# A change to a kernel

A Trainium2 kernel in raw Bass. Each change is traced through the code before it is run; then its result is given, and at the end why.

## The inputs

From the reference program:

~~~python
D_MODEL = 1024
BATCH = 1
SEQ = 128
DEPTH = 2
DEC_BATCH = 1
DEC_SEQ = 512
PAST_LEN = 128
GRID_W = 64
RET_HEADS = 4
RET_DK = 128
RET_DV = 256
RET_QK_W = RET_HEADS * RET_DK
RET_V_W = RET_HEADS * RET_DV
RET_CHUNK = 128
NA_HEADS = 8
NA_DH = 64
NA_W = NA_HEADS * NA_DH
NA_WIN_H = 8
NA_WIN_W = 16
Q_BLOCK = 128
D_FF = -(-8 * D_MODEL // (3 * 256)) * 256
ROPE_BASE = 10000.0
EPS = 1e-6
IN_WIDTHS = (RET_QK_W, RET_QK_W, RET_V_W, RET_V_W, NA_W, NA_W, NA_W)
IN_WIDTH = sum(IN_WIDTHS)
kernel_name = 'hybrid_retention_natten_diffusion_step'
_drawn_inputs = setup_inputs
def setup_inputs(seed: int = 0) -> dict:
    key = jax.random.key(seed)
    ks = jax.random.split(key, 24)
    f32 = jnp.float32
    nrm = lambda k, shape, s: jax.random.normal(k, shape, f32) * s
    gamma0 = 1.0 - 2.0 ** (-5.0 - np.arange(RET_HEADS, dtype=np.float32))
    logit0 = jnp.asarray(np.log(gamma0 / (1.0 - gamma0)), f32)
    return {
        'x_prompt': nrm(ks[0], (BATCH, SEQ, D_MODEL), 1.0),
        'x_sample': nrm(ks[1], (DEC_BATCH, DEC_SEQ, D_MODEL), 1.0),
        'cache_na_k': nrm(ks[2], (DEC_BATCH, DEPTH, PAST_LEN, NA_HEADS, NA_DH), 1.0),
        'cache_na_v': nrm(ks[3], (DEC_BATCH, DEPTH, PAST_LEN, NA_HEADS, NA_DH), 1.0),
        'state_ret': nrm(ks[4], (DEC_BATCH, DEPTH, 2, RET_HEADS, RET_DK, RET_DV), 0.5),
        'c': nrm(ks[5], (DEC_BATCH, D_MODEL), 1.0),
        'c_ctx': nrm(ks[6], (D_MODEL,), 1.0),
        'w_ada': nrm(ks[7], (DEPTH, D_MODEL, 6 * D_MODEL), 0.5 * D_MODEL ** -0.5),
        'b_ada': nrm(ks[8], (DEPTH, 6 * D_MODEL), 0.01),
        'norm_pre_mix': 1.0 + nrm(ks[9], (DEPTH, D_MODEL), 0.05),
        'norm_post_mix': 1.0 + nrm(ks[10], (DEPTH, D_MODEL), 0.05),
        'norm_pre_ffn': 1.0 + nrm(ks[11], (DEPTH, D_MODEL), 0.05),
        'norm_post_ffn': 1.0 + nrm(ks[12], (DEPTH, D_MODEL), 0.05),
        'w_in': nrm(ks[13], (DEPTH, D_MODEL, IN_WIDTH), D_MODEL ** -0.5),
        'ret_decay_logit': logit0[None, None, :] + nrm(ks[14], (DEPTH, 2, RET_HEADS), 0.1),
        'ret_gn_gain': 1.0 + nrm(ks[15], (DEPTH, RET_V_W), 0.05),
        'na_rpb': nrm(ks[16], (DEPTH, NA_HEADS, 2 * NA_WIN_H - 1, 2 * NA_WIN_W - 1), 0.02),
        'w_ret_out': nrm(ks[17], (DEPTH, RET_V_W, D_MODEL), RET_V_W ** -0.5),
        'w_na_out': nrm(ks[18], (DEPTH, NA_W, D_MODEL), NA_W ** -0.5),
        'w_gate': nrm(ks[19], (DEPTH, D_MODEL, 2 * D_MODEL), D_MODEL ** -0.5),
        'w_o': nrm(ks[20], (DEPTH, D_MODEL, D_MODEL), D_MODEL ** -0.5),
        'w_ffn_gate': nrm(ks[21], (DEPTH, D_MODEL, D_FF), D_MODEL ** -0.5),
        'w_ffn_up': nrm(ks[22], (DEPTH, D_MODEL, D_FF), D_MODEL ** -0.5),
        'w_ffn_down': nrm(ks[23], (DEPTH, D_FF, D_MODEL), D_FF ** -0.5),
    }
def setup_inputs(seed=0):
    import zlib
    import numpy as np
    out = dict(_drawn_inputs(seed))
    spreads = {}
    factors = {'norm_post_ffn': 2.787, 'na_rpb': 45.981}
    for name, (base, spread) in spreads.items():
        noise = np.random.default_rng([zlib.crc32(name.encode()), seed]).standard_normal(out[name].shape)
        drawn = base * np.exp(spread * noise) if base else spread * noise
        out[name] = __import__('jax').numpy.asarray(drawn.astype(out[name].dtype))
    for name, factor in factors.items():
        out[name] = (out[name] * factor).astype(out[name].dtype)
    return out
~~~

## The kernel

This version passes the check below. Parts that the changes do not touch are left out, as marked.

~~~python
from contextlib import ExitStack
import numpy as np
import concourse.bass as bass
from concourse import mybir
P = 128
D = 1024
KD = D // P
NS, NP_ = 512, 128
T = NS + NP_
HALF = T // 2
DEPTH = 2
RH, DV = 4, 256
# ... lines 13 to 21 left out
TILES = T // P
CUT = 3 * P
# ... lines 24 to 40 left out
BLOCKS = [(0, 2, 0), (0, 3, 1), (1, 3, 1), (2, 2, 2)]
# ... lines 42 to 44 left out
BIASW = 1280
# ... lines 46 to 51 left out
        self.step, self.count = step, 0
    def add(self, n=1):
        self.count += n * self.step
    def value(self, more=0):
        return self.count + more * self.step
class Units(Tally):
    def __init__(self, eng, tiles, ready, free):
        super().__init__()
        self.eng, self.tiles, self.ready, self.free = eng, tiles, ready, free
# ... lines 61 to 68 left out
    def get(self):
        self.eng.wait_ge(self.ready, self.count + 1)
        return self.tile()
    def release(self, instruction):
        instruction.then_inc(self.free[self.count % 2], 1)
        self.add()
    def wait_released(self, back):
        self.eng.wait_ge(self.free[(self.count - back) % 2], (self.count - back) // 2 + 1)
def build(nc, x_in, w_main, w_ada, params, decay, state_in, ctx_k, ctx_v, biases, cvec,
# ... lines 78 to 80 left out
    with ctx:
# ... lines 82 to 85 left out
        def at(name, shape, offset, dt=F32):
            return nc.alloc_sbuf_tensor_at(name, shape, dt, offset=arena0 + offset)
        def fixed(name, shape, dt=F32):
            n = int(np.prod(shape[1:])) * (2 if dt == F16 else 4)
            t = at(name, shape, top[0], dt)
            top[0] += -(-n // 32) * 32
            return t
        def sem(name):
            return ctx.enter_context(nc.semaphore(name))
        hmh = fixed("hmh", [P, KD, T], F32R)
        hml = fixed("hml", [P, KD, T], F32R)
        wl_at = top[0]
        wl = [fixed(f"wl{s}", [P, SLAB], F32R) for s in range(RING)]
        raw = [at(f"raw{s}", [P, SLAB], wl_at + s * SLAB * 4) for s in range(RING)]
        wh = [fixed(f"wh{s}", [P, SLAB], F32R) for s in range(RING)]
        csb = fixed("csb", [P, 2, D])
        rope = fixed("rope", [P, 2, NS])
        rel = fixed("rel", [P, RELW], F16)
        pos = fixed("pos", [P, 2, NS], F16)
# ... lines 105 to 110 stand in the diff
        nlg = fixed("nlg", [P, NL])
        lt = fixed("lt", [P, 6, NL])
        zh = fixed("zh", [P, 2])
        mod = fixed("mod", [P, DEPTH, 6 * KD, 2])
        am1 = fixed("am1", [P, DEPTH, KD, 2])
        am2 = fixed("am2", [P, DEPTH, KD, 2])
        gm1 = fixed("gm1", [P, DEPTH, KD, 2])
        gm2 = fixed("gm2", [P, DEPTH, KD, 2])
        epsc = fixed("epsc", [P, 1])
        flag = fixed("flag", [P, 1])
        flag_a = fixed("flag_a", [P, 1])
# ... lines 122 to 125 left out
        Z = top[0]
# ... lines 127 to 135 left out
        B = KD * T * 4
        merged = at("merged", [P, KD, T], Z)
        mix = at("mix", [P, TILES, D], Z)
        x = at("x", [P, TILES, D], Z + B)
        yret = at("yret", [P, KD, T], Z + B)
        r0 = Map(0)
        qs = r0("qs", [P, T]); ks = r0("ks", [P, T])
        kz_at = r0.p - Z
        qsw = r0("qsw", [P, NS]); ksw = r0("ksw", [P, NS])
        sg = r0("sg", [P, 2, T]); st = r0("st", [P, 2, DV]); xf = r0("xf", [P, 2, NS])
        assert r0.p <= Z + B, r0.p - Z - B
        r1 = Map(2 * B)
# ... lines 148 to 154 stand in the diff
        y = r1("y", [P, 2, T])
# ... lines 156 to 163 stand in the diff
        yrh = m0("yrh", [P, KD, T], F32R); yrl = m0("yrl", [P, KD, T], F32R)
        gate = m0("gate", [P, 4, T])
        n0 = Map(B)
# ... lines 167 to 170 left out
        gate_at = n0.p - Z
# ... lines 172 to 178 left out
        bias = [n0(f"bias{i}", [P, BIASW]) for i in range(2)]
# ... lines 180 to 219 left out
        sc = [ctx.enter_context(nc.psum_tensor(f"sc{i}", [P, 512], F32)) for i in range(2)]
        tp = [ctx.enter_context(nc.psum_tensor(f"tp{i}", [P, 512], F32)) for i in range(2)]
        def sems(names):
            return [sem(n) for n in names.split()]
# ... lines 224 to 226 left out
        unit_ready = sem("unit_ready")
        unit_free = [sem(f"unit_free{i}") for i in range(2)]
        unit_hi, const_in, cv_load, const_set, ada_done, cs_ready, mod_ready = sems("unit_hi const_in cv_load const_set ada_done cs_ready mod_ready")
# ... lines 230 to 240 stand in the diff
        bias_ready, lin_ready, lin_hi, av_half, av_free = sems("bias_ready lin_ready lin_hi av_half av_free")
        lin_free = [sem(f"lin_free{i}") for i in range(2)]
        nsc_ready, s_ready, e_ready, r_ready, d_ready, t_ready = sems("nsc_ready s_ready e_ready r_ready d_ready t_ready")
        pt_hi, pt_ready, pt_done = sems("pt_hi pt_ready pt_done")
        nkst_ready, nvst_ready, nv_saved, y_saved = sems("nkst_ready nvst_ready nv_saved y_saved")
        nk_saved = [sem(f"nk_saved{i}") for i in range(2)]
        hid_hi, hid_ready = sems("hid_hi hid_ready")
        block = ctx.enter_context(nc.Block())
        def f32(ap):
            return ap.bitcast(F32)
        def halves(ap):
            return ap.rearrange("p (a b) -> p a b", a=2)
# ... lines 253 to 282 left out
        def _(pe):
            U = Units(pe, unit, unit_ready, unit_free)
            slabs, heads, lins, downs, tiles = (Tally() for _ in range(5))
# ... lines 286 to 289 left out
            def linear(w, acts, chunks, wait_chunk=None):
                u = U.take()
                for k in range(chunks):
# ... lines 293 to 299 left out
                    for h in range(2):
                        mm = pe.matmul(u[:, h, 0:n], a[1], xs[h][0], start=False, stop=z)
                U.give(mm)
            def slab(cols):
# ... lines 304 to 306 left out
                hi, lo = (t[slot[i]][:, :].rearrange("p (k n) -> p k n", n=cols) for t in (wh, wl))
                return lambda k, c=0: (hi[:, k, c:c + P], lo[:, k, c:c + P]), hi, lo
            def slab_over(n=1):
                slab_done.extend([(unit_ready, U.count)] * n)
            def column(wait_chunk=None):
# ... lines 312 to 320 stand in the diff
                        for k in range(KD):
                            a = [m[:, k, t * P:(t + 1) * P] for m in (hmh, hml)]
                            hi, lo = parts[k // 4]
                            mm = product(out, a, (hi[:, k % 4, :], lo[:, k % 4, :]), k == 0, k == KD - 1)
                    U.give(mm)
                slab_over(2)
            def turn_tile():
                i = tiles.count
# ... lines 329 to 331 left out
                of = xu[:, i, :] if i < TILES else xs[i % 2][:, :]
                for c in range(KD):
                    mm = pe.transpose(banks(i)[c // 4][:, c % 4 * P:(c % 4 + 1) * P], of[:, c * P:(c + 1) * P], ident[:, :])
                mm.then_inc(tr_ready, 1)
                tiles.add()
            def first_columns(norm, tile_3, tile_4):
# ... lines 338 to 353 left out
                for n, (u, w) in enumerate(units):
                    for k in range(KD):
                        if n == 0 and k == 0:
                            pe.wait_ge(hm_ready, norm * TILES + TILES)
                        mm = product(u[:, 1, 0:T - CUT], w(k), [t[:, k, CUT:T] for t in (hmh, hml)], k == 0, k == KD - 1)
                    mm.then_inc(unit_ready, 1)
                    slab_done.append((unit_ready, U.count - 1 + n))
            pe.wait_ge(const_set, 2)
            pe.wait_ge(const_in, CONSTS)
# ... lines 363 to 392 stand in the diff
                        if i >= 2:
                            pe.wait_ge(p_full, heads.count * 5 + i - 1)
                        n = NS if i < 4 else P
# ... lines 396 to 405 left out
                    pe.wait_ge(s0_ready, heads.count + 1)
                    pe.wait_ge(qd_ready, heads.count + 1)
                    for c in range(2):
                        u = U.take()
                        cols = slice(c * P, (c + 1) * P)
                        for i in range(4):
                            if c == 0:
                                pe.wait_ge(p_ready, heads.count * 5 + i + 1)
                            product(u[:, 0, :], (vh[:, i, cols], vl[:, i, cols]),
# ... lines 415 to 418 left out
                        if c == 0:
                            pe.wait_ge(p_ready, heads.count * 5 + 5)
                        U.give(product(u[:, 1, 0:P], (vh[:, 4, cols], vl[:, 4, cols]),
                                       (ph[:, 4 * NS:], pl[:, 4 * NS:]), True, True))
# ... lines 423 to 435 stand in the diff
                    column()
                    column()
                    for n in range(4):
                        w, _, _ = slab(P)
                        linear(w, (yrh, yrl), KD,
                               (lambda k: pe.wait_ge(yr_ready, l * KD + k + 1)) if j == 0 and n == 0 else None)
                        slab_over()
# ... lines 443 to 449 stand in the diff
                        w, _, _ = slab(P)
                        for h in range(2):
                            bank = lins.count % 2
                            pe.wait_ge(lin_free[bank], lins.count // 2)
                            for k in range(KD):
                                mm = product(lin[:, bank, 0:HALF], w(k), [t[:, k, h * HALF:(h + 1) * HALF] for t in (hmh, hml)],
                                             k == 0, k == KD - 1)
                                if k == KD - 1:
                                    mm.then_inc(lin_ready, 1)
# ... lines 459 to 462 left out
                def score(g):
# ... lines 464 to 471 left out
                    if j < 4:
                        first, tiles, _ = BLOCKS[j]
# ... lines 474 to 476 left out
                        mm = product(sc[g % 2][:, n:n + P], q, [t[rows, p, :] for t in (ckh, ckl)], True, True)
                    else:
                        mm = product(sc[g % 2][:, 0:P], [t[rows, NS:T] for t in (nqh, nql)],
                                     [t[rows, NS:T] for t in (nkh, nkl)], True, True)
                    mm.then_inc(nsc_ready, 1)
                def turn(g):
# ... lines 483 to 486 left out
                    tiles = [BLOCKS[j][0] + i for i in range(BLOCKS[j][1])] + ["ctx"] if j < 4 else [4]
                    for i, t in enumerate(tiles):
                        to = PLACE[j][t] if j < 4 else 0
                        mm = pe.transpose(tp[g % 2][:, to * P:(to + 1) * P], s[:, g % 2, i * P:(i + 1) * P], ident[:, :])
                    mm.then_inc(t_ready, 1)
                def weigh(head, group):
# ... lines 493 to 508 left out
                    for i, (val, out, hi, lo) in enumerate(parts):
                        pe.matmul(out, val, hi, start=i == 0, stop=False)
                        mm = pe.matmul(out, val, lo, start=False, stop=i == len(parts) - 1)
                    mm.then_inc(pt_done, 1)
# ... lines 513 to 553 left out
                for t in range(TILES):
                    u = U.take()
                    cols = slice(t * P, (t + 1) * P)
                    for k in range(KD):
# ... lines 558 to 562 left out
                        hi, lo = parts[k]
                        for h in range(2):
                            ns = slice(h * 512, h * 512 + 512)
                            mm = product(u[:, h, :], (mh[:, k, cols], ml[:, k, cols]), (hi[:, 0, ns], lo[:, 0, ns]),
# ... lines 567 to 572 left out
                def down_tile(u, b, t, weights, first, last):
                    for n in range(2):
                        hi, lo = weights[n]
                        for k in range(2):
                            mm = product(u[:, n, :], [m[:, b % 2, k, t * P:(t + 1) * P] for m in (hidh, hidl)],
# ... lines 578 to 628 left out
        def _(g):
# ... lines 630 to 644 left out
            for l in range(DEPTH):
# ... lines 646 to 661 left out
                for head in range(2 * NPAIR):
                    if head >= 2:
                        g.wait_ge(s_ready, l * STEPS + (head - 1) * 5)
                    g.dma_start(bias[head % 2][:, :], biases[l * 2 * NPAIR + head]).then_inc(bias_in[head % 2], 16)
# ... lines 666 to 678 left out
                if l == 0:
                    g.wait_ge(gm_ready, 1)
                    for n, of in enumerate((gm1, gm2)):
                        for i in range(2):
                            g.dma_start(g_rows[0, n, i].rearrange("(c p) -> p c", p=P), of[:, 0, :, i], allow_slow_non_contiguous=True).then_inc(rows_out, 16)
# ... lines 684 to 686 left out
                if l:
                    g.wait_ge(x_saved, l * 16)
                g.dma_start(x[:, :, :], x_keep if l else x_in).then_inc(x_back, 16)
                g.wait_ge(hm_ready, (2 * l + 1) * TILES)
                if l == 0:
                    modulation(ADA)
                    g.wait_ge(gm_ready, 2)
                    for n, of in enumerate((gm1, gm2)):
                        for i in range(2):
                            g.dma_start(g_rows[1, n, i].rearrange("(c p) -> p c", p=P), of[:, 1, :, i], allow_slow_non_contiguous=True).then_inc(rows_out, 16)
# ... lines 697 to 702 left out
            g.wait_ge(st_saved, 16 * DEPTH * RH)
# ... lines 704 to 708 left out
        def _(act):
            U = Units(act, unit, unit_ready, unit_free)
            slabs, heads, lins, squares, tiles, hids = (Tally() for _ in range(6))
            def split(n=1):
                for _ in range(n):
                    i = slabs.count
                    if i < SLABS:
                        act.wait_ge(w_in[slot[i]], turn_of[i] * 16)
                        act.activation(wh[slot[i]][:, :], raw[slot[i]][:, :], ACT.Copy).then_inc(w_hi[slot[i]], 1)
                        slabs.add()
            def hi_of_unit(out, view, scale=1.0):
                act.activation(out, view, ACT.Copy, scale=scale).then_inc(unit_hi, 1)
            def root(of, spare, ss, rt, t):
                act.activation(spare, of, ACT.Square, accum_out=ss[:, t:t + 1]).then_inc(ss_ready, 1)
                squares.add()
                act.wait_ge(ss_ready, squares.count)
                act.activation(rt[:, t:t + 1], ss[:, t:t + 1], ACT.Sqrt, bias=epsc[:, 0:1], scale=1.0 / D).then_inc(rt_ready, 1)
            def modulated(t, scale, shift):
                i = tiles.count
# ... lines 728 to 730 left out
                for c in range(KD):
                    a = act.activation(zs[:, c, :], banks(i)[c // 4][:, c % 4 * P:(c % 4 + 1) * P], ACT.Identity,
                                       scale=scale[:, c, n:n + 1], bias=shift[:, c, n:n + 1])
                a.then_inc(tr_free, 1)
# ... lines 735 to 747 stand in the diff
            act.wait_ge(const_in, CONSTS)
            act.wait_ge(lg_z, 1)
            act.activation(lt[:, 0, :], lt[:, 1, :], ACT.Exp, scale=-1.0).then_inc(lg_e, 1)
            act.wait_ge(x_back, 16)
# ... lines 752 to 761 left out
            for c in range(KD):
                act.wait_ge(z_ready, c + 1)
                act.activation(hmh[:, c, :], xt[:, c, :], ACT.Copy).then_inc(zh_ready, 1)
            for l in range(DEPTH):
                for h in range(RH):
                    act.wait_ge(dst_ready, heads.count + 1)
                    if heads.count:
                        act.wait_ge(p_full, heads.count * 5)
# ... lines 770 to 776 left out
                    for n, (to, sw, scale) in enumerate(((qs, qsw, 1.0), (ks, ksw, K_SCALE))):
                        u = U.get()
                        for of, part in whole(u, to[:, :], l and h == 0):
                            a = act.activation(part, of, ACT.Copy, scale=scale)
                        U.release(a)
                        split()
# ... lines 783 to 790 stand in the diff
                    act.wait_ge(qd_full, heads.count + 1)
# ... lines 792 to 804 stand in the diff
                    for d in range(2):
                        act.activation(kz[:, d, :], tp[0][:, 0:P], ACT.Copy, scale=zh[:, d:d + 1])
                    act.drain()
                    act.activation(kzh[:, :, :], kz[:, :, :], ACT.Copy).then_inc(kz_hi, 1)
                    def p_split(i):
                        act.wait_ge(p_full, heads.count * 5 + i + 1)
                        n = NS if i < 4 else P
                        act.activation(ph[:, i * NS:i * NS + n], pst[:, i % 2, 0:n], ACT.Copy).then_inc(p_hi, 1)
                    def gate_c(c):
                        u = U.get()
# ... lines 815 to 823 left out
                    split()
                    for c in range(2):
                        u = U.get()
# ... lines 827 to 833 stand in the diff
                    heads.add()
                def high_parts(of):
                    for c in of:
                        act.activation(yrh[:, c, :], yret[:, c, :], ACT.Copy).then_inc(yr_hi, 1)
                for j in range(2):
                    for c in range(4):
# ... lines 840 to 847 stand in the diff
                    if j == 0:
                        act.wait_ge(yret_ready, heads.count)
                        high_parts(range(6, KD))
                    act.drain()
# ... lines 852 to 854 left out
                def keys_of_context(p, view):
                    act.wait_ge(nk_saved[p % 2], p // 2 * 16)
                    act.activation(nkst[:, p % 2, :], view, ACT.Copy).then_inc(nkst_ready, 1)
# ... lines 858 to 864 left out
                for n in range(2):
# ... lines 866 to 870 left out
                    a_.then_inc(unit_hi, 1)
# ... lines 872 to 875 left out
                    act.activation(nvst[:, n * 256:n * 256 + 256], u[:, 0, 0:256], ACT.Copy).then_inc(nvst_ready, 1)
# ... lines 877 to 879 left out
                    if n == 0:
                        act.wait_ge(cv_in, (l + 1) * 16)
                        act.activation(cvh, heads_of(cvr[:, :], 4)[:, 0], ACT.Copy).then_inc(cv_hi, 1)
                        act.wait_ge(ck_in, (l + 1) * 16)
                        act.activation(ckh[:, :, :], ckr[:, :, :], ACT.Copy).then_inc(ck_hi, 1)
                lin, av = U.tile(), U.tile(1)
                def negative_bias(head):
                    act.wait_ge(bias_in[head % 2], (l * NPAIR + head // 2 + 1) * 16)
                    act.activation(bias[head % 2][:, :], bias[head % 2][:, :], ACT.Copy, scale=-1.0).then_inc(bias_ready, 1)
                for head in range(2):
                    negative_bias(head)
                def half_column(p, h):
                    view = lin[:, lins.count % 2, 0:HALF]
                    act.wait_ge(lin_ready, lins.count + 1)
                    if p == NPAIR - 1:
                        act.activation(gate4[:, h // 2, h % 2 * HALF:(h % 2 + 1) * HALF], view, ACT.Copy).then_inc(lin_free[lins.count % 2], 1)
# ... lines 896 to 901 left out
                for g in range(STEPS + 3):
# ... lines 903 to 910 left out
                    if g % 5 == 2 and g > 5:
                        head = g // 5 - 1
                        to, of = (slice(64 * (i % 2), 64 * (i % 2) + 64) for i in (head, head + 1))
# ... lines 914 to 992 left out
        def _(dve):
            U = Units(dve, unit, unit_ready, unit_free)
            slabs, heads, lins, roots, hids, tiles, his, adas, layer, lows, merges = (Tally() for _ in range(11))
# ... lines 996 to 1007 left out
            def lo(out, full, hi):
                return dve.tensor_tensor(out, full, f32(hi), ALU.subtract)
# ... lines 1010 to 1022 left out
            def add_residual(of, t):
                dve.drain()
                dve.tensor_tensor(x[:, t, :], x[:, t, :], of, ALU.add).then_inc(xn_ready, 1)
# ... lines 1026 to 1033 left out
            def low_of_tile(t):
                lows.add()
                dve.wait_ge(hmh_ready, lows.count)
                lo(hml[:, :, t * P:(t + 1) * P], zs[:, :, :], hmh[:, :, t * P:(t + 1) * P]).then_inc(hm_ready, 1)
            def decays():
                dve.tensor_scalar(lt[:, 2, :], lt[:, 5, :], -1.0, None, ALU.mult)
                dve.drain()
# ... lines 1041 to 1043 left out
                dve.drain()
                dve.reciprocal(lt[:, 2, :], lt[:, 2, :])
                dve.drain()
                dve.tensor_tensor(lt[:, 2, :], lt[:, 0, :], lt[:, 2, :], ALU.mult)
                dve.drain()
                dve.tensor_tensor(lt[:, 3, :], lt[:, 2, :], lt[:, 2, :], ALU.mult)
                dve.drain()
                dve.tensor_scalar(lt[:, 4, :], lt[:, 3, :], 1.0 / 15, None, ALU.mult)
                for n in (13, 11, 9, 7, 5, 3):
                    dve.drain()
                    dve.scalar_tensor_tensor(out=lt[:, 4, :], in0=lt[:, 4, :], scalar=1.0 / n, in1=lt[:, 3, :], op0=ALU.add, op1=ALU.mult)
                dve.drain()
                dve.scalar_tensor_tensor(out=lt[:, 4, :], in0=lt[:, 4, :], scalar=1.0, in1=lt[:, 2, :], op0=ALU.add, op1=ALU.mult)
                dve.tensor_scalar(lt[:, 5, :], lt[:, 5, :], 0.0, None, ALU.min)
                dve.drain()
                dve.scalar_tensor_tensor(out=lg[:, :], in0=lt[:, 4, :], scalar=-2.0, in1=lt[:, 5, :], op0=ALU.mult, op1=ALU.add)
                dve.drain()
                dve.tensor_scalar(nlg[:, :], lg[:, :], -1.0, None, ALU.mult)
                dve.drain()
            def modulation(n):
                for _ in range(n):
# ... lines 1065 to 1070 left out
                    for which in range(2):
                        dve.drain()
# ... lines 1073 to 1077 left out
            def scales(l, parts):
                dve.drain()
                for out, part, gain, plus in parts:
                    a = dve.scalar_tensor_tensor(out=out[:, l], in0=mod[:, l, part:part + KD, :], scalar=plus,
                                                 in1=par[:, l, gain:gain + KD].unsqueeze(2).broadcast_to([P, KD, 2]),
                                                 op0=ALU.add, op1=ALU.mult)
                a.then_inc(mod_ready, 1)
                dve.drain()
            def scales_mix(l):
                scales(l, ((am1, SC1, N_PRE_MIX, 1.0),))
# ... lines 1088 to 1099 stand in the diff
                dve.reciprocal(rs[:, :], rs[:, :])
                dve.drain()
                dve.tensor_tensor(y[:, :, :], y[:, :, :], rs[:, :].unsqueeze(1).broadcast_to([P, 2, T]), ALU.mult)
                dve.drain()
                if h == 0 and layer.count:
                    dve.wait_ge(x_saved, layer.count * 16)
                for c in range(2):
                    a = dve.scalar_tensor_tensor(out=yret[:, h * 2 + c, :], in0=y[:, c, :],
                                                 scalar=par[:, layer.count, GN + h * 2 + c:GN + h * 2 + c + 1],
                                                 in1=sg[:, c, :], op0=ALU.mult, op1=ALU.mult)
                a.then_inc(yret_ready, 1)
# ... lines 1111 to 1121 left out
            for c in range(KD + 1):
# ... lines 1123 to 1127 left out
                if c >= 1:
                    dve.wait_ge(zh_ready, c)
                    lo(hml[:, c - 1, :], xt[:, c - 1, :], hmh[:, c - 1, :]).then_inc(hm0_ready, 1)
            for l in range(DEPTH):
                for h in range(RH):
                    at_f, at_b = (l * 2 * RH + d * RH + h for d in range(2))
                    dve.tensor_scalar(dst[:, :], rel[:, :], nlg[:, at_b:at_b + 1], None, ALU.mult)
                    dve.drain()
                    dve.scalar_tensor_tensor(out=dst[:, :], in0=rel[:, :], scalar=lg[:, at_f:at_f + 1], in1=dst[:, :],
                                             op0=ALU.mult, op1=ALU.min).then_inc(dst_ready, 1)
                    dve.wait_ge(dexp_ready, heads.count + 1)
                    for at_ in (DIAG, CTX_DIAG):
                        dve.tensor_tensor(dst[:, at_:at_ + P], dst[:, at_:at_ + P], ident[:, :], ALU.add)
                    for n, (a, b) in enumerate(((qs, qsw), (ks, ksw))):
# ... lines 1142 to 1148 stand in the diff
                        dve.drain()
                        dve.tensor_tensor(a[:, 0:NS], a[:, 0:NS], b[:, :], ALU.add).then_inc(roped, 1)
                    for n, (to, of, hi) in enumerate(((ql, qs, qh), (kl, ks, kh))):
                        dve.wait_ge(qk_hi, heads.count * 2 + n + 1)
                        lo(to[:, :], of[:, :], hi[:, :]).then_inc(qk_ready, 1)
                    dve.tensor_tensor(qsw[:, :], qs[:, 0:NS], xf[:, 0, :], ALU.mult)
                    dve.tensor_tensor(ksw[:, :], qs[:, 0:NS], xf[:, 1, :], ALU.mult).then_inc(qd_full, 1)
                    dve.wait_ge(qd_hi, heads.count + 1)
                    lo(qdl[:, 0, :], qsw[:, :], qdh[:, 0, :])
# ... lines 1158 to 1170 stand in the diff
                    def decay_(i):
                        dve.wait_ge(sc_ready, heads.count * 5 + i + 1)
                        n, at_ = (NS, DIAG - P * i) if i < 4 else (P, CTX_DIAG)
                        dve.tensor_tensor(pst[:, i % 2, 0:n], sc[i % 2][:, 0:n], dst[:, at_:at_ + n], ALU.mult)\
                           .then_inc(p_full, 1)
                    def p_lo(i):
                        n = NS if i < 4 else P
                        dve.wait_ge(p_hi, heads.count * 5 + i + 1)
                        lo(pl[:, i * NS:i * NS + n], pst[:, i % 2, 0:n], ph[:, i * NS:i * NS + n]).then_inc(p_ready, 1)
                    decay_(0)
                    decay_(1)
                    dve.wait_ge(kz_hi, heads.count + 1)
                    lo(kzl[:, :, :], kz[:, :, :], kzh[:, :, :]).then_inc(kz_ready, 1)
                    p_lo(0)
                    p_lo(1)
                    dve.drain()
# ... lines 1187 to 1191 left out
                    dve.drain()
# ... lines 1193 to 1196 left out
                    heads.add()
                def low_parts(of):
                    for c in of:
                        dve.wait_ge(yr_hi, l * KD + c + 1)
                        lo(yrl[:, c, :], yret[:, c, :], yrh[:, c, :]).then_inc(yr_ready, 1)
                for j in range(2):
                    for c in range(4):
# ... lines 1204 to 1210 stand in the diff
                            low_parts(range(KD))
                        elif l == 0 and c == 3:
                            modulation(5 if j == 0 else 6)
                    for c in range(4):
                        u = U.get()
                        dve.wait_ge(gate_ready, l * 2 + j + 1)
                        U.release(dve.tensor_tensor(halves(merged[:, j * 4 + c, :]), u[:, :, 0:HALF], halves(gate[:, c, :]), ALU.mult))
# ... lines 1218 to 1220 left out
                dve.drain()
# ... lines 1222 to 1228 left out
                for n in range(2):
# ... lines 1230 to 1241 left out
                    if n == 0:
                        dve.wait_ge(cv_hi, l + 1)
                        lo(cvl, heads_of(cvr[:, :], 4)[:, 0], cvh).then_inc(cv_ready, 1)
                        dve.wait_ge(ck_hi, l + 1)
                        lo(ckl[:, :, :], ckr[:, :, :], ckh[:, :, :]).then_inc(ck_ready, 1)
                lin, av = U.tile(), U.tile(1)
                dve.drain()
                def half_column(p, h):
                    if p < NPAIR - 1:
                        hi, to = (nqk[(p + 1) % 2][h // 2 * 2 + i][:, h % 2 * HALF:(h % 2 + 1) * HALF] for i in range(2))
                        dve.wait_ge(lin_hi, l * 12 + p * 4 + h + 1)
                        dve.scalar_tensor_tensor(out=to, in0=lin[:, lins.count % 2, 0:HALF], scalar=-Q_SCALE if h < 2 else 1.0,
                                                 in1=f32(hi), op0=ALU.mult, op1=ALU.subtract).then_inc(lin_free[lins.count % 2], 1)
                    lins.add()
                for g in range(STEPS + 3):
# ... lines 1257 to 1267 left out
                    if g < STEPS:
# ... lines 1269 to 1271 left out
                        dve.tensor_scalar(s[:, g % 2, 0:n], s[:, g % 2, 0:n], rsum[:, v:v + 1], None, ALU.mult).then_inc(d_ready, 1)
                    for p, h in halves_at(g):
                        half_column(p, h)
                    if g % 5 == 2 and g > 5:
                        of = g // 5 - 1
                        rows = slice(64 * (of % 2), 64 * (of % 2) + 64)
                        dve.wait_ge(av_half, l * 2 * NPAIR + of + 1)
                        dve.tensor_tensor(yna[rows, of // 2, :], flat(av[:, :, :])[rows, 0:T], avs[rows, :], ALU.add).then_inc(av_free, 1)
# ... lines 1280 to 1469 left out
~~~

## The check

Each version is built for the chip and then run in the instruction-level simulator with its race detector on. The run must end, and the outputs must be finite and agree with the reference within bounds. A version can fail by a data race, a semaphore race, a deadlock, NaN or inf, wrong values, a read of memory that it has not written, or a refusal by the build. The simulator fills memory that was never written with NaN and refuses most reads of bytes that still belong to an earlier tile.

## Change 1, to the kernel above

~~~diff
--- before.py
+++ after.py
@@ -105,6 +105,7 @@
         zpos = fixed("zpos", [P, 2])
         ident = fixed("ident", [P, P])
         ones = fixed("ones", [P, P])
+        ones_r = fixed("ones_r", [P, P], F32R)
         par = fixed("par", [P, DEPTH, NPAR])
         NL = DEPTH * 2 * RH
         lg = fixed("lg", [P, NL])
@@ -148,7 +149,9 @@
         qh = r1("qh", [P, T], F32R); ql = r1("ql", [P, T], F32R)
         kh = r1("kh", [P, T], F32R); kl = r1("kl", [P, T], F32R)
         qdh = r1("qdh", [P, 2, NS], F32R); qdl = r1("qdl", [P, 2, NS], F32R)
-        vh = r1("vh", [P, 5, DV], F32R); vl = r1("vl", [P, 5, DV], F32R)
+        vh = r1("vh", [P, 6, DV], F32R); vl = r1("vl", [P, 6, DV], F32R)
+        vm = r1("vm", [P, 5]); sm = r1("sm", [P, 2])
+        ph_at = r1.p
         ph = r1("ph", [P, 4 * NS + P], F32R); pl = r1("pl", [P, 4 * NS + P], F32R)
         dst = r1("dst", [P, RELW])
         s0r = r1("s0r", [P, 2, DV]); s0h = r1("s0h", [P, 2, DV], F32R); s0l = r1("s0l", [P, 2, DV], F32R)
@@ -156,8 +159,9 @@
         pst_at = r1.p
         pst = r1("pst", [P, 2, NS])
         r1.p = pst_at
-        sq2 = r1("sq2", [P, 2, T])
         rs = r1("rs", [P, T])
+        sq2 = at("sq2", [P, 2, T], ph_at)
+        sq2h = at("sq2h", [P, 2, T], Z + 2 * B, F32R); sq2l = at("sq2l", [P, 2, T], Z + 2 * B + 2 * T * 4, F32R)
         r2 = Map(kz_at)
         kz = r2("kz", [P, 2, P]); kzh = r2("kzh", [P, 2, P], F32R); kzl = r2("kzl", [P, 2, P], F32R)
         m0 = Map(2 * B)
@@ -230,11 +234,11 @@
         ss_ready, rt_ready, rr_ready, xn_ready, xs_ready = sems("ss_ready rt_ready rr_ready xn_ready xs_ready")
         tr_ready, tr_free, hmh_ready, hm_ready, z_ready, zh_ready, hm0_ready = sems("tr_ready tr_free hmh_ready hm_ready z_ready zh_ready hm0_ready")
         wo_done, gm_ready, rows_out, gains_in = sems("wo_done gm_ready rows_out gains_in")
-        y_ready, x_saved, x_back = sems("y_ready x_saved x_back")
+        x_saved, x_back = sems("x_saved x_back")
         lg_e, lg_z, dst_ready, dexp_ready, swap_ready, roped, qk_hi, qk_ready = sems("lg_e lg_z dst_ready dexp_ready swap_ready roped qk_hi qk_ready")
-        qd_full, qd_hi, qd_ready, s0_in, s0_hi, s0_ready = sems("qd_full qd_hi qd_ready s0_in s0_hi s0_ready")
+        qd_full, qd_hi, qd_ready, s0_in, s0_centred, s0_hi, s0_ready = sems("qd_full qd_hi qd_ready s0_in s0_centred s0_hi s0_ready")
         sc_ready, p_full, p_hi, p_ready, kt_ready, kz_hi, kz_ready = sems("sc_ready p_full p_hi p_ready kt_ready kz_hi kz_ready")
-        st_psum, st_ready, st_saved, ysq_ready, yret_ready = sems("st_psum st_ready st_saved ysq_ready yret_ready")
+        st_psum, st_ready, st_saved, sq_hi, ysq_ready, yret_ready, vm_ready, ones_set = sems("st_psum st_ready st_saved sq_hi ysq_ready yret_ready vm_ready ones_set")
         gate_ready, yr_hi, yr_ready, merged_ready, yn_hi, yn_ready, m_hi, m_ready = sems("gate_ready yr_hi yr_ready merged_ready yn_hi yn_ready m_hi m_ready")
         ck_in, ck_hi, ck_ready, cv_in, cv_hi, cv_ready = sems("ck_in ck_hi ck_ready cv_in cv_hi cv_ready")
         bias_in = [sem(f"bias_in{i}") for i in range(2)]
@@ -312,9 +316,9 @@
                 w, _, _ = slab(P)
                 linear(w, (hmh, hml), KD, wait_chunk)
                 slab_over()
-            def values():
+            def values(groups):
                 parts = [slab(256)[1:] for _ in range(2)]
-                for tiles in (range(4), range(4, 5)):
+                for tiles in groups:
                     u = U.take()
                     for t in tiles:
                         out = u[:, t % 4 // 2, t % 2 * 256:t % 2 * 256 + 256]
@@ -363,30 +367,25 @@
             for _ in range(TILES):
                 turn_tile()
             for l in range(DEPTH):
-                def feature_sums(of):
+                def head_squares():
+                    pe.wait_ge(ones_set, 1)
+                    pe.wait_ge(ysq_ready, heads.count)
                     u = U.take()
                     for hf in range(2):
                         for c in range(2):
-                            mm = pe.matmul(u[:, hf, 0:HALF], ones[:, :], of[:, c, hf * HALF:(hf + 1) * HALF],
-                                           start=c == 0, stop=c == 1)
+                            for part in (sq2h, sq2l):
+                                mm = pe.matmul(u[:, hf, 0:HALF], ones_r[:, :], part[:, c, hf * HALF:(hf + 1) * HALF],
+                                               start=c == 0 and part is sq2h, stop=c == 1 and part is sq2l)
                     U.give(mm)
-                def head_means():
-                    pe.wait_ge(y_ready, heads.count)
-                    feature_sums(y)
-                def head_squares():
-                    pe.wait_ge(ysq_ready, heads.count)
-                    feature_sums(sq2)
                 for h in range(RH):
                     if l and h == 0:
                         first_columns(2 * l - 1, True, KD)
                     else:
                         column((lambda k: pe.wait_ge(hm0_ready, k + 1)) if h == 0 else None)
-                        if h:
-                            head_means()
                         column()
                         if h:
                             head_squares()
-                    values()
+                    values((range(4, 5), range(4)))
                     pe.wait_ge(qk_ready, heads.count * 2 + 2)
                     pe.transpose(tp[0][:, 0:P], ks[:, NS:T], ident[:, :]).then_inc(kt_ready, 1)
                     def score(i):
@@ -423,13 +422,11 @@
                     pe.wait_ge(kz_ready, heads.count + 1)
                     for d in range(2):
                         mm = product(tp[1][:, d * DV:(d + 1) * DV], (kzh[:, d, :], kzl[:, d, :]),
-                                     (vh[:, 4, :], vl[:, 4, :]), True, True)
+                                     (vh[:, 5, :], vl[:, 5, :]), True, True)
                     mm.then_inc(st_psum, 1)
                     heads.add()
                 for j in range(2):
                     column()
-                    if j == 0:
-                        head_means()
                     column()
                     if j == 0:
                         head_squares()
@@ -443,7 +440,7 @@
                 column()
                 column()
                 for _ in range(2):
-                    values()
+                    values((range(4), range(4, 5)))
                 lin, av = U.tile(), U.tile(1)
                 def half_columns():
                     for _ in range(2):
@@ -735,13 +732,11 @@
                 act.wait_ge(tr_free, i + 1)
                 act.activation(hmh[:, :, t * P:(t + 1) * P], zs[:, :, :], ACT.Copy).then_inc(hmh_ready, 1)
                 tiles.add()
-            def head_deviations():
-                U.add()
-                U.wait_released(1)
-                act.activation(sq2[:, :, :], y[:, :, :], ACT.Square).then_inc(ysq_ready, 1)
             def head_root():
                 u = U.get()
                 U.release(act.activation(halves(rs[:, :]), u[:, :, 0:HALF], ACT.Sqrt, bias=epsc[:, 0:1], scale=1.0 / DV))
+            act.wait_ge(const_set, 2)
+            act.activation(ones_r[:, :], ones[:, :], ACT.Copy).then_inc(ones_set, 1)
             act.wait_ge(cv_load, 16)
             act.activation(csb[:, :, :], csb[:, :, :], ACT.Silu).then_inc(cs_ready, 1)
             act.wait_ge(const_set, 2)
@@ -783,8 +778,8 @@
                         act.drain()
                         act.activation(sw[0:64, :], to[64:P, 0:NS], ACT.Copy)
                         act.activation(sw[64:P, :], to[0:64, 0:NS], ACT.Copy).then_inc(swap_ready, 1)
-                        if h:
-                            (head_deviations, head_root)[n]()
+                        if h and n == 1:
+                            head_root()
                     for n, (to, of) in enumerate(((qh, qs), (kh, ks))):
                         act.wait_ge(roped, heads.count * 2 + n + 1)
                         act.activation(to[:, :], of[:, :], ACT.Copy).then_inc(qk_hi, 1)
@@ -792,13 +787,18 @@
                     act.activation(qdh[:, 0, :], qsw[:, :], ACT.Copy)
                     act.activation(qdh[:, 1, :], ksw[:, :], ACT.Copy).then_inc(qd_hi, 1)
                     u = U.get()
-                    hi_of_unit(vh[:, 0:4, :].rearrange("p (a b) n -> p a (b n)", a=2), u[:, :, :])
+                    act.activation(vh[:, 5, :], u[:, 0, 0:DV], ACT.Copy)
+                    act.wait_ge(vm_ready, heads.count * 2 + 1)
+                    act.activation(vh[:, 4, :], u[:, 0, 0:DV], ACT.Identity, bias=vm[:, 4:5]).then_inc(unit_hi, 1)
                     U.add()
                     u = U.get()
-                    hi_of_unit(vh[:, 4, :], u[:, 0, 0:DV])
+                    act.wait_ge(vm_ready, heads.count * 2 + 2)
+                    for t in range(4):
+                        a = act.activation(vh[:, t, :], u[:, t // 2, t % 2 * DV:(t % 2 + 1) * DV], ACT.Identity, bias=vm[:, t:t + 1])
+                    a.then_inc(unit_hi, 1)
                     U.add()
                     split()
-                    act.wait_ge(s0_in, (heads.count + 1) * 16)
+                    act.wait_ge(s0_centred, heads.count + 1)
                     act.activation(s0h[:, :, :], s0r[:, :, :], ACT.Copy).then_inc(s0_hi, 1)
                     act.wait_ge(kt_ready, heads.count + 1)
                     act.wait_ge(qd_ready, heads.count + 1)
@@ -827,7 +827,9 @@
                         act.activation(y[:, c, 0:NS], u[:, 0, :], ACT.Copy)
                         U.release(act.activation(y[:, c, NS:T], u[:, 1, 0:P], ACT.Copy))
                     act.drain()
-                    act.activation(flag_a[:, :], epsc[:, :], ACT.Copy).then_inc(y_ready, 1)
+                    act.activation(sq2[:, :, :], y[:, :, :], ACT.Square)
+                    act.drain()
+                    act.activation(sq2h[:, :, :], sq2[:, :, :], ACT.Copy).then_inc(sq_hi, 1)
                     act.wait_ge(st_psum, heads.count + 1)
                     act.wait_ge(st_saved, heads.count * 16)
                     act.activation(st[:, :, :], tp[1][:, :].rearrange("p (d n) -> p d n", d=2), ACT.Copy).then_inc(st_ready, 1)
@@ -840,8 +842,8 @@
                         u = U.get()
                         U.release(act.activation(halves(gate[:, c, :]), u[:, :, 0:HALF], ACT.Copy))
                         split()
-                        if j == 0 and c < 2:
-                            (head_deviations, head_root)[c]()
+                        if j == 0 and c == 1:
+                            head_root()
                         if j == 0 and c == 1:
                             act.wait_ge(yret_ready, heads.count - 1)
                             high_parts(range(6))
@@ -1088,12 +1090,16 @@
             def scales_ffn(l):
                 scales(l, ((am2, SC2, N_PRE_FFN, 1.0), (gm1, G1, N_POST_MIX, 0.0), (gm2, G2, N_POST_FFN, 0.0)))
                 dve.memset(flag[:, :], 0.0).then_inc(gm_ready, 1)
-            def head_means():
-                u = U.get()
-                for c in range(2):
-                    a = dve.scalar_tensor_tensor(out=halves(y[:, c, :]), in0=u[:, :, 0:HALF], scalar=-1.0 / DV,
-                                                 in1=halves(y[:, c, :]), op0=ALU.mult, op1=ALU.add)
-                U.release(a)
+            def head_squares():
+                dve.wait_ge(sq_hi, heads.count)
+                lo(sq2l[:, :, :], sq2[:, :, :], sq2h[:, :, :]).then_inc(ysq_ready, 1)
+            def negative_means(out, of):
+                dve.tensor_reduce(out, of, mybir.AxisListType.X, ALU.add)
+                dve.drain()
+                return dve.tensor_scalar(out, out, -1.0 / DV, None, ALU.mult)
+            def centred(t, of):
+                return dve.scalar_tensor_tensor(out=vl[:, t, :], in0=of, scalar=vm[:, t:t + 1], in1=f32(vh[:, t, :]),
+                                                op0=ALU.add, op1=ALU.subtract)
             def head_norm(h):
                 U.add()
                 U.wait_released(1)
@@ -1142,7 +1148,7 @@
                         U.add()
                         split()
                         if h and n == 0:
-                            head_means()
+                            head_squares()
                         dve.wait_ge(swap_ready, heads.count * 2 + n + 1)
                         dve.tensor_tensor(a[:, 0:NS], a[:, 0:NS], rope[:, 0, :], ALU.mult)
                         dve.tensor_tensor(b[:, :], b[:, :], rope[:, 1, :], ALU.mult)
@@ -1158,13 +1164,23 @@
                     lo(qdl[:, 1, :], ksw[:, :], qdh[:, 1, :]).then_inc(qd_ready, 1)
                     if h:
                         head_norm(h - 1)
+                    u = U.get()
+                    negative_means(vm[:, 4:5], u[:, 0, 0:DV]).then_inc(vm_ready, 1)
                     wait_hi()
+                    lo(vl[:, 5, :], u[:, 0, 0:DV], vh[:, 5, :])
+                    U.release(centred(4, u[:, 0, 0:DV]))
+                    dve.wait_ge(s0_in, (heads.count + 1) * 16)
+                    negative_means(sm[:, :], s0r[:, :, :])
+                    dve.drain()
+                    for d in range(2):
+                        a = dve.tensor_scalar(s0r[:, d, :], s0r[:, d, :], sm[:, d:d + 1], None, ALU.add)
+                    a.then_inc(s0_centred, 1)
                     u = U.get()
-                    U.release(lo(vl[:, 0:4, :].rearrange("p (a b) n -> p a (b n)", a=2), u[:, :, :],
-                                 vh[:, 0:4, :].rearrange("p (a b) n -> p a (b n)", a=2)))
+                    negative_means(vm[:, 0:4], u[:, :, :].rearrange("p a (b n) -> p (a b) n", b=2)).then_inc(vm_ready, 1)
                     wait_hi()
-                    u = U.get()
-                    U.release(lo(vl[:, 4, :], u[:, 0, 0:DV], vh[:, 4, :]))
+                    for t in range(4):
+                        a = centred(t, u[:, t // 2, t % 2 * DV:(t % 2 + 1) * DV])
+                    U.release(a)
                     split()
                     dve.wait_ge(s0_hi, heads.count + 1)
                     lo(s0l[:, :, :], s0r[:, :, :], s0h[:, :, :]).then_inc(s0_ready, 1)
@@ -1204,7 +1220,7 @@
                         U.add()
                         split()
                         if j == 0 and c == 0:
-                            head_means()
+                            head_squares()
                         if j == 0 and c == 1:
                             head_norm(RH - 1)
                             dve.wait_ge(st_saved, heads.count * 16)
~~~

### Trace

1. The diff, hunk by hunk.
 - `ones_r`: 512 B fixed F32R; Z moves up.
 - `vh`, `vl` grow to 6 rows; `vm`, `sm` are new; `ph_at` is recorded.
 - `sq2` moves onto `ph`; `sq2h`, `sq2l` go to Z+2B; `rs` goes to `pst_at`.
 - Semaphores: `y_ready` goes; `s0_centred`, `sq_hi`, `vm_ready`, `ones_set` come.
 - PE: `values(groups)`; the means unit goes; the squares use `ones_r` with a hi/lo split; the state product reads row 5.
 - ACT: `ones_r` copy; `head_deviations` removed; centred `vh`; Square and its high part at the head's end.
 - DVE: `head_means` replaced by `head_squares`; means of v and s0; `centred`.

2. Do the unit counts still agree? For h >= 1 PE takes q column, k column, squares, values tile 4, values tiles 0-3. ACT gets q at n=0, k at n=1, then `head_root` gets and releases the squares, then two gets with `U.add()`. DVE adds at n=0 and n=1, `head_norm` adds once and waits `wait_released(1)`, then gets and releases two. All three see five. In the gate loop: columns 0 and 1, squares, columns 2 and 3. `head_root` at c==1 and `head_norm` at c==1 fall after the second column's add. The counts match.

3. Squares handshake. ACT raises `sq_hi` once per head; in the next head DVE waits `sq_hi >= heads.count` and raises `ysq_ready`; PE waits `ysq_ready >= heads.count`. For h=1: 1, 1, 1. For the last head of layer 1, in the gate loop: 8, 8, 8. PE issues both columns before waiting, so DVE at n=0 is not held by it. No cycle appears here.

4. `sq2` over `ph`. It is 5120 B against 8704 B of `ph`. ACT writes it after getting both y units; the second unit's last product reads `ph[:, 4 * NS:]`, and matmuls complete in order, so PE reads are over. DVE's `p_lo` reads of `ph` precede `p_ready`, on which PE waited. The next write of `ph` by `p_split` follows `head_root`, whose unit follows `ysq_ready`, raised by DVE's read of `sq2`. Closed.

5. `sq2h`, `sq2l` over q and k. `qh`, `ql`, `kh`, `kl` are 2560 B each from Z+2B; `sq2h` covers 0-5119, `sq2l` 5120-10239. The score products end before `p_full`, which ACT passed through `p_split`. DVE writes `sq2l` after `sq_hi`. The next `qh` write is after `head_root` in ACT order, which waited for the PE reads. In the last head `high_parts(range(6))` writes `yrh` bytes 0-15359 over them, again after `head_root`. Ordered.

6. `rs` over `pst`. ACT writes `rs` in the next head after its unit is ready; that unit needs `ysq_ready`, which DVE raises after its last `p_lo` read of `pst`. ACT's own `pst` reads are earlier. DVE's next `decay_` follows `head_norm` and its drains. The map end: old `pst_at`+7680; new peak is 2048 B of rows plus about 64 B plus 4096 B, about 6208, so this map shrinks. The 512 B for `ones_r` meets an arena total that cannot be formed from the printed lines.

7. Row 5 life. `vh` spans 18432-24575 from Z+2B, `vl` 24576-30719. PE's state product reads row 5 last; ACT waits `st_psum` before the next head. `yrl` starts at 20480 and covers row 5, but DVE waits `st_saved >= heads.count * 16` at c==1 before its printed `low_parts`. Rows 0-4 feed y, row 5 feeds the state, so the saved state stays uncentred as required.

8. v arithmetic. Tile 4 goes first: t=4 gives `u[:, 0, 0:256]`, matching `u[:, 0, 0:DV]`. DVE reduces, drains, scales by -1/256, raises `vm_ready` to 2*heads+1; ACT adds it as bias; after `unit_hi` DVE computes (u + vm) - vh. For tiles 0-3 the view `(a b) n` gives four sums, and t maps to `t // 2, t % 2`. `vm_ready` reaches 2*heads+2. Each stream has at most one PSUM input, legal for VectorE. `vm` was complete when ACT waited on it, so DVE's scalar read after `unit_hi` is ordered.

9. Bank conflict? On the first value unit ACT runs `act.activation(vh[:, 5, :], u[:, 0, 0:DV], ACT.Copy)` right after `U.get()`, before its `vm_ready` wait, while DVE's `tensor_reduce` reads the same bank after its own `U.get()`. Nothing orders these two reads. The Trainium skill's PSUM page says hardware raises `PSUM_COLLISION` even for two reads. Neither read alters data, so in memory terms there is no conflict of values; whether the simulator's detector counts two reads is not settled by the printed lines. The second unit has no such pair, because ACT waits `vm_ready` first. The suspicion stays open.

10. s0. DVE waits `s0_in`, sums, drains, scales, drains, adds in place, raises `s0_centred`. ACT waits that before `s0h`; DVE's `lo` follows `s0_hi`. Centring s0 and v over DV makes y zero-mean, which replaces the removed subtraction. The reload of `s0r` is in left-out lines; its last DVE reader still raises `s0_ready`.

11. Does the earlier `s0_in` wait block? ACT then waits for the second unit and its `vm_ready`; PE's second unit needs the squares/k slots, already released by ACT. The DMA issue lines are left out; nothing printed ties that load to this head's second value unit.

12. `ones_r`. ACT waits `const_set >= 2`, copies, raises `ones_set`; PE waits 1. The wait now precedes the Silu and `cs_ready`; the setters of `const_set` are left out. The accumulation starts once per half on c==0 with `sq2h` and stops on c==1 with `sq2l`, one bank per half. ones are exact, and hi plus lo keeps precision.

13. Removed waits. `y_ready` ordered y for PE and DVE; now ACT squares y after its drain, and DVE touches y only after `head_root` releases. Nothing is lost.

14. Weighing: counts, overlays, values and printed waits close. The riskiest overlay is `sq2h` over `qh`, closed by `head_root`'s `U.get()`. What remains is the unordered pair of PSUM reads in step 9, plus unseen space and `const_set` lines. A pass is forecast, with B as the main alternative.

Verdict before the run: it passes the check (chance of passing: 71 in 100).

### Result

The version failed with a data race.

~~~text
PsumBankConflict: PSUM bank conflict (core 0): DVE READ(unit0) and the earlier Activation READ(unit0) both use PSUM bank 0, partitions 0-31, and nothing orders them: the earlier instruction is Activation instruction #52 and engine DVE is only synchronized with Activation instructions through #51.
Prior Instruction I-16519 : ACT Activation wait:S[unit_ready]>=3 out=[dt.float32r@vh_110_set+1280:[[1536, 128], [1, 256]]] in=[dt.float32@unit0_set:[[1024, 128], [1, 256]], 0, 1, 0] func=ActivationFunctionType.Copy 
Current Instruction I-19079 : DVE TensorReduce wait:S[unit_ready]>=3 out=[dt.float32@vm_112_set+4:[[5, 128], [1, 1]]] in=[dt.float32@unit0_set:[[1024, 128], [1, 256]]] op=AluOpType.add axis=AxisListType.X 
~~~

## Trying a fix

Step 9 found this: Activation #52, the copy into `vh[:, 5, :]` (`vh_110_set+1280`), and DVE's `TensorReduce` into `vm_112_set+4` both read `unit0`, bank 0, after `unit_ready` 3; DVE is ordered only through #51. The copy must follow `vm_ready`.

~~~diff
--- before.py
+++ after.py
@@ -788,6 +788,6 @@
                     act.activation(qdh[:, 1, :], ksw[:, :], ACT.Copy).then_inc(qd_hi, 1)
                     u = U.get()
+                    act.wait_ge(vm_ready, heads.count * 2 + 1)
                     act.activation(vh[:, 5, :], u[:, 0, 0:DV], ACT.Copy)
-                    act.wait_ge(vm_ready, heads.count * 2 + 1)
                     act.activation(vh[:, 4, :], u[:, 0, 0:DV], ACT.Identity, bias=vm[:, 4:5]).then_inc(unit_hi, 1)
                     U.add()
~~~

DVE raises `vm_ready` after its reduction and a drain, so both Activation reads come after that read; `unit_hi` on the second one holds DVE's later reads. DVE needs nothing from the moved copy before `vm_ready`, so no cycle arises, and no count or address changes. The second value unit already waits first. A fault in the later overlays or in left-out lines could still show, yet the printed orders close. Chance of passing: 85 in 100.

The patched version passed the check.

The run confirms that the reordered wait closes the fault, and the check found no second one; the patched version was not run on a chip. That `unit_hi` holds DVE's later reads rests on `wait_hi()`, whose body is left out; the passing run agrees with it. The copy's overlap with DVE's reduction was the fault itself; the patch also gives up the copy's overlap with the scaling of `vm[:, 4:5]` and with DVE's work before the reduction. "The copy must follow `vm_ready`" is too strong: DVE's reduction could instead wait for a semaphore raised by the copy.

## Why change 1 failed

The rule that decides is in the Trainium skill's PSUM page: two engines must not access one bank and quadrant at once, reads against reads included. On trn2 an actual overlap raises `PSUM_COLLISION` and colliding readers mostly get wrong data, so outputs could be wrong too. Before the change DVE's first read of a value unit stood behind `wait_hi()`, after ACT's read.

The trace in hindsight. Step 9 found the very pair and did not settle it. It said "in memory terms there is no conflict of values", and left open whether two reads count. The page it cited says that colliding reads return wrong data, so the claim was false for the chip. The check lists a data race among the failures, and nothing printed orders the two reads on any head. Step 14 said that the printed waits close, which was false for this pair; it should have ranked the pair first and forecast a failure by a data race. The overlay of `sq2h` over `qh`, which it called the riskiest overlay, raised no fault when the patched version ran.

To carry over. When a change lets two of TensorE, ScalarE and VectorE access the same PSUM bank and 32-partition quadrant, check for each such pair of accesses that a chain of waits starts one only after the other has completed; two reads conflict as well, and one ready semaphore on which both engines wait does not order them against each other.
